# A change to a kernel

A Trainium2 kernel in raw Bass. Each change is traced through the code before it is run; then its result is given, and at the end why.

## The inputs

From the reference program:

~~~python
D_MODEL = 1024
BATCH = 1
SEQ = 512
DEPTH = 1
CHUNK = 64
Q_BLOCK = 128
FOX_HEADS = 8
FOX_HEAD_DIM = 64
FOX_WIDTH = FOX_HEADS * FOX_HEAD_DIM
GLA_HEADS = 4
GLA_KEY_DIM = 128
GLA_VAL_DIM = 256
GLA_QK_WIDTH = GLA_HEADS * GLA_KEY_DIM
GLA_V_WIDTH = GLA_HEADS * GLA_VAL_DIM
GLA_GATE_RANK = 16
GLA_GATE_TEMP = 16.0
GLA_NORM_EPS = 1e-5
PEER_HEADS = 8
PEER_N_KEYS = 128
PEER_N_EXPERTS = PEER_N_KEYS * PEER_N_KEYS
PEER_QUERY_DIM = 256
PEER_HALF = PEER_QUERY_DIM // 2
PEER_TOPK = 16
PEER_TOKEN_BLOCK = 128
ALPHA = (2.0 * DEPTH) ** 0.25
BETA = (8.0 * DEPTH) ** -0.25
LN_EPS = 1e-5
IN_SPLIT_SIZES = (FOX_WIDTH, FOX_WIDTH, FOX_WIDTH, FOX_HEADS,
                  GLA_QK_WIDTH, GLA_QK_WIDTH, GLA_V_WIDTH, GLA_V_WIDTH, GLA_GATE_RANK,
                  D_MODEL, D_MODEL)
IN_WIDTH = sum(IN_SPLIT_SIZES)
IN_SPLIT_POINTS = tuple(int(v) for v in np.cumsum(IN_SPLIT_SIZES)[:-1])
kernel_name = "hybrid_fox_gla_peer_block"
_drawn_inputs = setup_inputs
def setup_inputs(seed: int = 0) -> dict:
    key = jax.random.key(seed)
    ks = jax.random.split(key, 17)
    f32 = jnp.float32
    nrm = lambda k, shape: jax.random.normal(k, shape, f32)
    L = DEPTH
    return {
        "x": nrm(ks[0], (BATCH, SEQ, D_MODEL)),
        "w_in": nrm(ks[1], (L, D_MODEL, IN_WIDTH)) * D_MODEL ** -0.5,
        "fox_f_bias": 3.0 + 0.5 * nrm(ks[2], (L, FOX_HEADS)),
        "gla_gate_up": nrm(ks[3], (L, GLA_GATE_RANK, GLA_QK_WIDTH)) * GLA_GATE_RANK ** -0.5,
        "gla_gate_bias": 0.1 * nrm(ks[4], (L, GLA_QK_WIDTH)),
        "gla_norm_gain": 1.0 + 0.02 * nrm(ks[5], (L, GLA_HEADS, GLA_VAL_DIM)),
        "w_out_fox": nrm(ks[6], (L, FOX_WIDTH, D_MODEL)) * FOX_WIDTH ** -0.5,
        "w_out_gla": nrm(ks[7], (L, GLA_V_WIDTH, D_MODEL)) * GLA_V_WIDTH ** -0.5,
        "w_out": nrm(ks[8], (L, D_MODEL, D_MODEL)) * (D_MODEL ** -0.5 * BETA),
        "ln1_gain": 1.0 + 0.02 * nrm(ks[9], (L, D_MODEL)),
        "ln1_bias": 0.02 * nrm(ks[10], (L, D_MODEL)),
        "peer_w_query": nrm(ks[11], (L, D_MODEL, PEER_HEADS, PEER_QUERY_DIM)) * D_MODEL ** -0.5,
        "peer_sub_keys": nrm(ks[12], (L, PEER_HEADS, 2, PEER_N_KEYS, PEER_HALF)) * PEER_HALF ** -0.5,
        "peer_expert_u": nrm(ks[13], (L, PEER_N_EXPERTS, D_MODEL)) * D_MODEL ** -0.5,
        "peer_expert_v": nrm(ks[14], (L, PEER_N_EXPERTS, D_MODEL)) * BETA,
        "ln2_gain": 1.0 + 0.02 * nrm(ks[15], (L, D_MODEL)),
        "ln2_bias": 0.02 * nrm(ks[16], (L, D_MODEL)),
    }
def setup_inputs(seed=0):
    import zlib
    import numpy as np
    out = dict(_drawn_inputs(seed))
    spreads = {}
    factors = {'gla_norm_gain': 3.729, 'ln2_gain': 2.862, 'ln2_bias': 2.858}
    for name, (base, spread) in spreads.items():
        noise = np.random.default_rng([zlib.crc32(name.encode()), seed]).standard_normal(out[name].shape)
        drawn = base * np.exp(spread * noise) if base else spread * noise
        out[name] = __import__('jax').numpy.asarray(drawn.astype(out[name].dtype))
    for name, factor in factors.items():
        out[name] = (out[name] * factor).astype(out[name].dtype)
    return out
~~~

## The kernel

This version passes the check below. Parts that the changes do not touch are left out, as marked.

~~~python
from contextlib import ExitStack
import concourse.bass as bass
from concourse import mybir
ALU = mybir.AluOpType
ACT = mybir.ActivationFunctionType
AX = mybir.AxisListType
F32 = mybir.dt.float32
F32R = mybir.dt.float32r
BF16 = mybir.dt.bfloat16
U32 = mybir.dt.uint32
P = 128
D = 1024
S = 512
KC = D // P
TB = S // P
CHUNK = 64
NCH = S // CHUNK
FH, FD = 8, 64
# ... lines 19 to 37 left out
ND = S - P
# ... lines 39 to 58 left out
def build(nc, xT, x, mix_stream, fox_stream, small_w, fox_f_bias, gate_up, gate_bias, gla_gain,
          ln1_gain, ln1_bias, ln2_gain, ln2_bias, keysT, expert_uT, expert_v, out):
    gate_dram = nc.dram_tensor("gate_scratch", [NKEY, P, ND], F32, kind="Internal").ap()
    act_dram = nc.dram_tensor("activation_scratch", [NKEY, P, S], F32, kind="Internal").ap()
    with ExitStack() as ctx:
        origin = (nc.sbuf_base + 127) // 128 * 128
        ctx.enter_context(nc.sbuf_tensor("arena", [P, (411 * KIB // 2 + 128) // 4], F32))
        def at(name, shape, dt, kib):
            return nc.alloc_sbuf_tensor_at(name, shape, dt, offset=origin + int(kib * KIB))
# ... lines 68 to 70 left out
        x_hi = at("x_hi", [P, KC, S], F32R, 80)
        x_lo = at("x_lo", [P, KC, S], F32R, 96)
        Q = 112
        small_sb = at("small_sb", [P, KC, SMALL], F32, Q + 0)
        glrT = at("glrT", [GRANK + 1, S], F32, Q + 1.5)
        gate_up_sb = at("gate_up_sb", [GRANK + 1, GH * GK], F32, Q + 3.5)
        xT_raw = at("xT_raw", [P, KC, S], F32, Q + 48)
        f_hi = at("f_hi", [P, 4, S], F32R, Q + 0)
        f_lo = at("f_lo", [P, 4, S], F32R, Q + 8)
        fqT = at("fqT", [P, 4, S], F32, Q + 16)
        fkT = at("fkT", [P, 4, S], F32, Q + 24)
        fv = at("fv", [P, TB, 512], F32, Q + 32)
        kdec = at("kdec", [P, TB, 512], F32, Q + 40)
        gv = at("gv", [P, TB, D], F32, Q + 48)
        gqT = at("gqT", [P, GH, S], F32, Q + 64)
        la = at("la", [P, TB, 512], F32, Q + 72)
        probs = at("probs", [P, 4, S], F32, Q + 72)
        state = at("state", [P, 2, GH, GV], F32, Q + 16)
        o = at("o", [P, TB, D], F32, Q + 24)
        o_hi = at("o_hi", [P, KC, S], F32R, Q + 40)
        o_lo = at("o_lo", [P, KC, S], F32R, Q + 56)
        silu_a = at("silu_a", [P, TB, S], F32, Q + 72)
        sig_a = at("sig_a", [P, 2, S], F32, Q + 72)
        sig_b = at("sig_b", [P, 2, S], F32, Q + 76)
        m_hi = at("m_hi", [P, KC, S], F32R, Q + 16)
        m_lo_parts = [at("m_lo_a", [P, 4, S], F32R, Q + 32), at("m_lo_b", [P, 4, S], F32R, Q + 80 + 3)]
# ... lines 97 to 108 left out
        act = [at(f"act{i}", [P, UNIT, ND], F32, q) for i, q in enumerate((Q + 32, Q + 38, Q + 52))]
        wt_hi = at("wt_hi", [P, WT, ND], F32R, Q + 60)
        wt_lo = at("wt_lo", [P, WT, ND], F32R, Q + 67.5)
        ln_g2 = at("ln_g2", [P, D], F32, 80)
        ln_b2 = at("ln_b2", [P, D], F32, 84)
        E = Q + 80
        ident = at("ident", [P, P], F32, E)
        ident_b = at("ident_b", [P, P], BF16, E + 0.5)
        mask_b = at("mask_b", [P, P], BF16, E + 0.75)
# ... lines 118 to 127 stand in the diff
        logf2 = at("logf2", [FH, S], F32, E + 11)
        zero_row = at("zero_row", [FH, S], F32, Q + 72)
        tmp = at("tmp", [P, 2, S], F32, E + 9)
        pT = at("pT", [P, 2, S], F32, E + 9)
        top_v = at("top_v", [P, HP, TOPK], F32, E + 3)
        top_i = at("top_i", [P, HP, TOPK], U32, E + 4)
        top_if = at("top_if", [P, HP, TOPK], F32, E + 5)
        best = at("best", [P, PH, TOPK], F32, E + 6)
        pos = at("pos", [P, PH, TOPK], U32, E + 6.5)
        pos_i = at("pos_i", [P, 2, PH, TOPK], U32, E + 4)
        pos_f = at("pos_f", [P, 2, PH, TOPK], F32, E + 3)
        ijg = at("ijg", [P, 2, 3, P], F32, E + 7)
        aidx = at("aidx", [P, NPICK], U32, E + 10)
        zeros = at("zeros", [P, P], F32, E + 13)
        spare = at("spare", [P, P], F32, E + 10.5)
        eidx = at("eidx", [P, NPICK], U32, E + 0.5)
        weight = at("weight", [P, NPICK], F32, E + 1)
        act_out = [at("act_out_a", [P, S], F32, Q + 56), at("act_out_b", [P, S], F32, Q + 58)]
# ... lines 146 to 156 left out
        f_bias = tiny[0:FH, 224:225]
# ... lines 158 to 161 left out
        bank = [ctx.enter_context(nc.psum_tensor(f"bank{i}", [P, 512], F32)) for i in range(8)]
        fox_bank = [bank[0], bank[1]]
        fill_bank = [bank[2 if p % 2 == 0 else 7] for p in range(5 * TB)] + [bank[4], bank[5], bank[7], bank[6]]
        o_bank = [[bank[4], bank[5]], [bank[6], bank[3]]]
        def sem(name):
            return ctx.enter_context(nc.semaphore(name))
        landed = [sem(f"landed{i}") for i in range(STAGE)]
        hi_done, split_done, quarter_used = sem("hi_done"), sem("split_done"), sem("quarter_used")
        const_made, pool_step = sem("const_made"), sem("pool_step")
# ... lines 171 to 177 stand in the diff
        fill_done, fill_evac = sem("fill_done"), sem("fill_evac")
        fox_logits, fox_max, fox_exp, fox_norm = sem("fox_logits"), sem("fox_max"), sem("fox_exp"), sem("fox_norm")
        fox_turned, fox_pT, fox_pv, fox_hi, fox_split = sem("fox_turned"), sem("fox_pT"), sem("fox_pv"), sem("fox_hi"), sem("fox_split")
        kv_done, state_done, o_read, o_evac = sem("kv_done"), sem("state_done"), sem("o_read"), sem("o_evac")
        rms_sqrt, silu_ready, o_gated = sem("rms_sqrt"), sem("silu_ready"), sem("o_gated")
        wout_done = sem("wout_done")
        oT_done, oT_hi, oT_split = sem("oT_done"), sem("oT_hi"), sem("oT_split")
        sig_ready, merged, m_hi_done, m_split = sem("sig_ready"), sem("merged"), sem("m_hi_done"), sem("m_split")
        x_in, ln_var, ln_sqrt, x1_ready, acc_ready = sem("x_in"), sem("ln_var"), sem("ln_sqrt"), sem("x1_ready"), sem("acc_ready")
        x1T_done, x1T_hi, x1T_split = sem("x1T_done"), sem("x1T_hi"), sem("x1T_split")
        q_evac, keys_in = sem("q_evac"), sem("keys_in")
        sc_done, sc_evac = sem("sc_done"), sem("sc_evac")
        best_ready, gate_exp, eidx_ready = sem("best_ready"), sem("gate_exp"), sem("eidx_ready")
        zeros_made, zero_filled, scat_ready = sem("zeros_made"), sem("zero_filled"), sem("scat_ready")
        scattered = [sem(f"scattered{b}") for b in range(DENSE)]
        gathered = [sem(f"gathered{i}") for i in range(GATHER)]
        act_got = [sem(f"act_got{i}") for i in range(NPICK // CHUNK_PICKS)]
        picked, value_split = sem("picked"), sem("value_split")
        act_written = [sem("act_written_a"), sem("act_written_b")]
        gates_in = [sem(f"gates_in{i}") for i in range(UNITS_HELD)]
        act_in = [sem(f"act_in{i}") for i in range(UNITS_HELD)]
        gelu_done, wt_mul, wt_hi_done, wt_done = sem("gelu_done"), sem("wt_mul"), sem("wt_hi_done"), sem("wt_done")
        ffn_done = sem("ffn_done")
        ln2_in, ln2_var, ln2_sqrt, y_ready, y_out = sem("ln2_in"), sem("ln2_var"), sem("ln2_sqrt"), sem("y_ready"), sem("y_out")
        act_step, dve_step = sem("act_step"), sem("dve_step")
# ... lines 203 to 208 left out
        PT_UNITS = ["fq", "fk", "z", "fv", "sfx", "tot"]
        AUX = ["z", "sfx", "tot"]
        FILL = [("gk", r) for r in range(TB)] + [("gq", r) for r in range(TB)]
        FILL += [(name, r) for name in ("gv0", "gv1", "gg0", "gg1") for r in range(TB)]
        FILL_LAG = 2
        STREAMED = ["fq", "fk", "fv", "gk", "gq", "gv0", "gv1", "gg0", "gg1"]
# ... lines 215 to 220 left out
                    used += h % 2
                elif r == TB - 1:
                    used += 2
            return used
        def wait_fill(eng, p):
            name, r = FILL[p]
            if name == "gq":
                eng.wait_ge(quarter_used, first_fill + 4 + r + 1)
            elif r == TB - 1:
# ... lines 230 to 235 stand in the diff
            else:
                by_column = name in ("fq", "fk", "gq")
                eng.wait_ge(quarter_used, 4 * STREAMED.index(name) + (r + 1 if by_column else 4))
        def wait_split(eng, n):
            tile = n - first_expert
            if on_vector(tile):
                eng.wait_ge(value_split, sum(on_vector(k) for k in range(tile + 1)))
            else:
                eng.wait_ge(split_done, n + 1 - sum(on_vector(k) for k in range(tile + 1)))
        block = ctx.enter_context(nc.Block())
        @block.sync
        def _(sp):
# ... lines 248 to 253 left out
            def zero_fill(f):
                if f == 0:
                    sp.wait_ge(zeros_made, 1)
                u = NKEY * ND // P // FILLS
                cells = gate_dram.rearrange("i j t -> (i j t)").rearrange("(p n c) -> p n c", p=P, c=P)
                sp.dma_start(cells[:, u * f:u * f + u, :],
                             zeros[:].unsqueeze(1).broadcast_to([P, u, P])).then_inc(zero_filled, 16)
# ... lines 261 to 278 left out
            for t in range(TB):
                sp.wait_ge(y_ready, t + 1)
                sp.dma_start(out[t * P - P:t * P, :] if t else out[S - P:S, :], x1[:, t - 1, :] if t else acc0[:]).then_inc(y_out, 16)
            sp.wait_ge(y_out, 16 * TB)
        @block.gpsimd
        def _(pool):
            steps = [0]
            def step(ins):
                steps[0] += 1
                ins.then_inc(pool_step, 1)
                pool.wait_ge(pool_step, steps[0])
            step(nc.gpsimd.memset(ident[:], 0.0))
# ... lines 291 to 297 stand in the diff
            step(nc.gpsimd.affine_select(out=ident[:], in_=ident[:], compare_op=ALU.not_equal, fill=1.0, base=0,
                                         pattern=[[-1, P]], channel_multiplier=1))
            step(nc.gpsimd.affine_select(out=ident_b[:], in_=ident_b[:], compare_op=ALU.not_equal, fill=1.0, base=0,
                                         pattern=[[-1, P]], channel_multiplier=1))
            step(nc.gpsimd.affine_select(out=mask_b[:], in_=mask_b[:], compare_op=ALU.is_ge, fill=NEG, base=0,
                                         pattern=[[-1, P]], channel_multiplier=1))
            step(nc.gpsimd.affine_select(out=later[:], in_=later[:], compare_op=ALU.is_ge, fill=0.0, base=-1,
                                         pattern=[[-1, P]], channel_multiplier=1))
# ... lines 306 to 313 stand in the diff
            nc.gpsimd.iota(iota_n[:], pattern=[[1, NKEY]], base=0, channel_multiplier=0,
                           allow_small_or_imprecise_dtypes=True).then_inc(const_made, 1)
            def split_low(n, slot, width):
# ... lines 317 to 323 stand in the diff
            rows = expert_v.rearrange("e p c -> (e p) c")
            def gather_act(k):
                nc.gpsimd.indirect_dma_start(out=weight[:, k:k + 1], out_offset=None, in_=acts,
                                             in_offset=bass.IndirectOffsetOnAxis(ap=aidx[:, k:k + 1], axis=0)
                                             ).then_inc(act_got[k // CHUNK_PICKS], 16)
            def gather_row(k):
                if k >= GATHER:
                    pool.wait_ge(picked, 2 * (k - GATHER + 1))
                nc.gpsimd.indirect_dma_start(out=gat[:, k % GATHER, :], out_offset=None, in_=rows,
# ... lines 333 to 369 left out
        def _(pe):
            mm, tr = nc.tensor.matmul, nc.tensor.transpose
            def mm3(dst, l_hi, l_lo, r_hi, r_lo, first, last):
                mm(dst, l_lo, r_hi, start=first, stop=False)
                mm(dst, l_hi, r_lo, start=False, stop=False)
                return mm(dst, l_hi, r_hi, start=False, stop=last)
            quarter = [0]
            def columns(dst, a_hi, a_lo, kc=KC):
# ... lines 378 to 380 left out
                for k in range(kc):
                    c = slice(k * P, (k + 1) * P)
# ... lines 383 to 385 left out
            def rows(dsts, a_hi, a_lo):
                for q in range(4):
# ... lines 388 to 390 left out
                    for kk in range(2):
                        k = 2 * q + kk
                        c = slice(kk * 512, kk * 512 + 512)
                        for t in range(TB):
                            r = slice(t * P, (t + 1) * P)
# ... lines 396 to 401 left out
            for k in range(KC):
                if k % 2 == 0:
                    pe.wait_ge(xt_in[k // 2], 16)
                ins = mm(bank[7][0:SMALL, :], small_sb[:, k, :], xT_raw[:, k, :], start=(k == 0), stop=(k == KC - 1))
            ins.then_inc(small_done, 1)
            for u, name in enumerate(PT_UNITS):
                b = bank[4 * (u % 2):4 * (u % 2) + 4]
# ... lines 409 to 418 left out
                elif name == "z":
                    pe.wait_ge(gate_up_in, 32)
                    for t in range(TB):
                        mm(b[t][:], glrT[:, t * P:(t + 1) * P], gate_up_sb[:], start=True, stop=True).then_inc(aux_done, 1)
                elif name == "sfx":
                    pe.wait_ge(la_ready, TB)
                    pe.wait_ge(const_made, 1)
                    for t in range(TB):
                        mm(b[t][:], later[:], la[:, t, :], start=True, stop=True).then_inc(aux_done, 1)
                elif name == "tot":
                    for h in range(GH):
                        for t in range(TB):
                            ins = mm(b[h][:, 2 * t:2 * t + 2], la[:, t, h * GK:(h + 1) * GK], chunk_ind,
                                     start=True, stop=True)
                        ins.then_inc(aux_done, 1)
                else:
                    rows(b, x_hi, x_lo)
# ... lines 436 to 443 stand in the diff
                dst = fill_bank[p]
                opens = half == 0 and quarters[0] == 0
                if opens and 2 <= p < 2 + TB:
                    pe.wait_ge(kdec_ready, p - 1)
                elif opens and 2 + TB <= p < 5 * TB:
                    pe.wait_ge(fill_evac, p - 1 - TB)
                elif opens and p == 5 * TB + 2:
                    pe.wait_ge(fill_evac, 4 * TB)
                elif opens and p >= 5 * TB:
                    pe.wait_ge(o_evac, TB if p == 5 * TB + 3 else TB - 1)
                for k in [4 * half + q for q in quarters]:
                    if name == "gq":
                        n = first_fill + 4 + r
                        if k == 0:
                            pe.wait_ge(split_done, n + 1)
                        c = slice(k * P, (k + 1) * P)
                        ins = mm3(dst[:], w_hi[:, n % RING, c], w_lo[:, n % RING, c], x_hi[:, k, :], x_lo[:, k, :],
                                  k == 0, k == KC - 1)
                        if k == KC - 1:
                            ins.then_inc(quarter_used, 1)
                    else:
                        n = 4 * STREAMED.index(name) + k // 2
                        if r == 0 and k % 2 == 0:
                            pe.wait_ge(split_done, n + 1)
                        c, t = slice(k % 2 * 512, k % 2 * 512 + 512), slice(r * P, (r + 1) * P)
                        ins = mm3(dst[:], x_hi[:, k, t], x_lo[:, k, t], w_hi[:, n % RING, c], w_lo[:, n % RING, c],
                                  k == 0, k == KC - 1)
                        if r == TB - 1 and k % 2 == 1:
# ... lines 472 to 515 stand in the diff
                if c == 1:
                    pe.wait_ge(fox_split, 4)
                for h in range(GH):
                    if c < NCH:
                        fill(NS + c, [h])
                        t, p0 = c // 2, CHUNK * (c % 2)
                        if c == 0 and h == 0:
                            pe.wait_ge(fill_evac, 3 * TB)
                        if 4 * c + h >= 2:
                            pe.wait_ge(state_done, 4 * c + h - 1)
                        mm(bank[h % 2][:, 0:GV], kdec[p0:p0 + CHUNK, t, h * GK:(h + 1) * GK],
                           gv[p0:p0 + CHUNK, t, h * GV:(h + 1) * GV], start=True, stop=True).then_inc(kv_done, 1)
                    if c >= 1:
                        r = c - 1
                        t, p0 = r // 2, CHUNK * (r % 2)
# ... lines 531 to 533 left out
                        mm(o_bank[t % 2][h // 2][p0:p0 + CHUNK, (h % 2) * GV:(h % 2 + 1) * GV],
                           gqT[:, h, r * CHUNK:(r + 1) * CHUNK], state[:, r % 2, h, :], start=True, stop=True).then_inc(o_read, 1)
            for i in range(2 * 5 * TB, 2 * len(FILL)):
                fill(i)
            quarter[0] += 24
            for v in range(KC):
                if v % 4 == 0:
                    pe.wait_ge(o_gated, v + 4)
                for t in range(TB):
                    ins = tr(bank[v][:, t * P:(t + 1) * P], o[:, t, v * P:(v + 1) * P], ident[:])
                ins.then_inc(oT_done, 1)
            for d in range(KC):
                b = bank[4 * (d % 2):4 * (d % 2) + 4]
# ... lines 547 to 556 left out
            def turn_x1(t):
                pe.wait_ge(x1_ready, t + 1)
                for half in range(2):
                    for j in range(4):
                        k = 4 * half + j
                        ins = tr(bank[2 * t + half][:, j * P:(j + 1) * P], x1[:, t, k * P:(k + 1) * P], ident[:])
                    ins.then_inc(x1T_done, 1)
            pe.wait_ge(merged, KC - 1)
            for t in range(TB):
                r = slice(t * P, (t + 1) * P)
                for half in range(2):
                    for k in range(KC):
# ... lines 569 to 572 left out
                        c = slice(k % 2 * 512, k % 2 * 512 + 512)
                        ins = mm3(bank[2 * t + half][:], m_hi[:, k, r], m_lo_parts[k // 4][:, k % 4, r],
# ... lines 575 to 584 left out
            for c in range(HP):
                if c >= 4:
                    pe.wait_ge(q_evac, c - 3)
                columns(bank[4 + c % 4][:], x_hi, x_lo)
            pe.wait_ge(q_evac, HP)
            pe.wait_ge(keys_in, 16)
            def key_scores(t):
                for g in range(4):
                    if t >= 1:
                        pe.wait_ge(sc_evac, 4 * (t - 1) + g + 1)
                    for j in range(4):
                        hp = 4 * g + j
                        ins = mm(bank[4 + g][:, j * P:(j + 1) * P], qT[:, t, hp, :], keys[:, hp, :],
                                 start=True, stop=True)
                    ins.then_inc(sc_done, 1)
            def score_tile(tile):
# ... lines 601 to 605 left out
                for c in range(KC):
                    w = slice(c * P, (c + 1) * P)
                    ins = mm3(bank[tile % 2][:], w_hi[:, s, w], w_lo[:, s, w], x_hi[:, c, :], x_lo[:, c, :],
# ... lines 609 to 615 left out
            def value_part(v, b, half):
                n = first_value + v
                s, w = n % RING, v % WT
                r, c = slice((b - 1) * P, b * P), slice(half * 512, half * 512 + 512)
                return mm3(bank[2 * b + half][:], wt_hi[:, w, r], wt_lo[:, w, r], w_hi[:, s, c], w_lo[:, s, c],
# ... lines 621 to 637 left out
        def _(sc):
            act_f = nc.scalar.activation
            steps = [0]
            def step(ins):
                steps[0] += 1
                ins.then_inc(act_step, 1)
                sc.wait_ge(act_step, steps[0])
            next_hi = [0]
            def round_quarter(n, slot, width, land, free):
# ... lines 647 to 649 left out
                act_f(w_hi[:, slot, 0:width], stage[:, slot % STAGE, 0:width], ACT.Copy).then_inc(hi_done, 1)
# ... lines 651 to 660 left out
            for k in range(KC):
                if k % 2 == 0:
                    sc.wait_ge(xt_in[k // 2], 16)
                if k == 4:
                    ahead(0)
                act_f(x_hi[:, k, :], xT_raw[:, k, :], ACT.Copy).then_inc(xt_hi, 1)
            ahead(3)
            sc.wait_ge(const_made, 1)
            sc.wait_ge(small_done, 1)
            act_f(glrT[0:GRANK, :], bank[7][32:32 + GRANK, :], ACT.Copy).then_inc(glr_ready, 1)
            sc.wait_ge(bias_in, 16)
            step(act_f(logf[:], bank[7][0:FH, :], ACT.Identity, bias=f_bias))
# ... lines 673 to 680 stand in the diff
                    ahead(seen + 5 + (r if name in ("fq", "fk") else 0 if name in AUX else 3))
                    wait_product(sc, name, r)
                    if name == "fq":
                        if r == 0:
                            sc.wait_ge(xt_split, KC)
                        act_f(fqT[:, r, :], b[:], ACT.Copy, scale=FD ** -0.5).then_inc(proj_evac, 1)
                    elif name == "fk":
                        act_f(fkT[:, r, :], b[:], ACT.Copy).then_inc(proj_evac, 1)
                    elif name == "fv":
                        act_f(fv[:, r, :], b[:], ACT.Copy).then_inc(proj_evac, 1)
                    elif name == "z":
                        if r == 0:
                            sc.wait_ge(cum_ready, 1)
                        if r >= 2:
                            sc.wait_ge(la_ready, r - 1)
                        step(act_f(la[:, r, :], b[:], ACT.Copy))
# ... lines 697 to 699 left out
                    elif name == "sfx":
# ... lines 701 to 705 left out
            NS = FH * TB
            def evac_fill(p):
                name, r = FILL[p]
                wait_fill(sc, p)
                if name == "gq":
                    act_f(gqT[:, r, :], fill_bank[p][:], ACT.Copy, scale=GK ** -0.5).then_inc(fill_evac, 1)
                elif name == "gg0":
                    act_f(silu_a[:, r, :], fill_bank[p][:], ACT.Silu).then_inc(fill_evac, 1)
                else:
                    c = 512 * (name == "gv1")
                    if p == 2 * TB:
                        sc.wait_ge(xt_split, KC)
# ... lines 718 to 736 stand in the diff
                ahead(first_fill + fill_quarters_used(min(max(done, 0), NS)) + 7)
                if i >= 5 and (i - 5) % 8 == 7:
                    c = (i - 5) // 8
                    sc.wait_ge(fox_pv, i - 4)
                    act_f(f_hi[:, c, :], bank[5 + c % 2][:], ACT.Copy).then_inc(fox_hi, 1)
            sc.dma_start(gla_gain_sb[:], gla_gain.broadcast_to([P, D])).then_inc(gla_gain_in, 16)
            for t in range(TB):
                ahead(first_fill + fill_quarters_used(NS + 2 * t + 1) + 7)
                evac_fill(4 * TB + t)
# ... lines 746 to 748 left out
                for half in range(2):
                    b = o_bank[t % 2][half]
                    act_f(o[:, t, half * 512:half * 512 + 512], b[:], ACT.Copy)
# ... lines 752 to 764 left out
            for v in range(KC):
                sc.wait_ge(oT_done, v + 1)
                act_f(o_hi[:, v, :], bank[v][:], ACT.Copy).then_inc(oT_hi, 1)
            def round_merged(d):
                sc.wait_ge(merged, d + 1)
                act_f(m_hi[:, d, :], sig_b[:, d % 2, :], ACT.Copy).then_inc(m_hi_done, 1)
            for d in range(KC):
                b = bank[4 * (d % 2):4 * (d % 2) + 4]
# ... lines 773 to 790 left out
            sc.dma_start(ln_g1[:], ln1_gain.broadcast_to([P, D])).then_inc(gain_in, 16)
            sc.dma_start(ln_b1[:], ln1_bias.broadcast_to([P, D])).then_inc(gain_in, 16)
            def round_x1(t):
                for half in range(2):
                    sc.wait_ge(x1T_done, 2 * t + half + 1)
                    act_f(x_hi[:, 4 * half:4 * half + 4, t * P:(t + 1) * P],
                          bank[2 * t + half][:].rearrange("p (k t) -> p k t", k=4), ACT.Copy).then_inc(x1T_hi, 1)
# ... lines 798 to 804 left out
            for c in range(HP):
                ahead(first_query + c + 5)
                sc.wait_ge(quarter_used, first_query + c + 1)
                act_f(qT[:, :, c, :], bank[4 + c % 4][:].rearrange("p (t n) -> p t n", t=TB), ACT.Copy).then_inc(q_evac, 1)
            for t in range(TB):
                for g in range(4):
                    sc.wait_ge(sc_done, 4 * t + g + 1)
                    act_f(score[t][:, 4 * g:4 * g + 4, :],
                          bank[4 + g][:].rearrange("p (a n) -> p a n", a=4), ACT.Copy).then_inc(sc_evac, 1)
# ... lines 814 to 816 left out
            def gelu_tile(t):
# ... lines 818 to 820 left out
                act_f(act_out[t % 2][:], bank[t % 2][:], ACT.Gelu).then_inc(gelu_done, 1)
# ... lines 822 to 835 left out
            def round_weight(v):
# ... lines 837 to 839 left out
                act_f(wt_hi[:, v % WT, :], act[v // UNIT % UNITS_HELD][:, v % UNIT, :], ACT.Copy).then_inc(wt_hi_done, 1)
# ... lines 841 to 855 left out
            for half in range(2):
                act_f(bank[half][:], x1[:, DENSE, half * 512:half * 512 + 512], ACT.Copy, scale=ALPHA).then_inc(acc_ready, 1)
# ... lines 858 to 860 left out
            for v in range(1, NKEY):
# ... lines 862 to 868 left out
                if v == LN_FIRST:
                    sc.wait_ge(picked, 2 * NPICK)
                    sc.dma_start(ln_g2[:], ln2_gain.broadcast_to([P, D])).then_inc(ln2_in, 16)
                    sc.dma_start(ln_b2[:], ln2_bias.broadcast_to([P, D])).then_inc(ln2_in, 16)
# ... lines 873 to 877 left out
        def _(dve):
            v = nc.vector
            steps = [0]
            def step(ins):
                steps[0] += 1
                ins.then_inc(dve_step, 1)
                dve.wait_ge(dve_step, steps[0])
            for k in range(KC):
                dve.wait_ge(xt_hi, k + 1)
                v.tensor_tensor(x_lo[:, k, :], xT_raw[:, k, :], x_hi[:, k, :], ALU.subtract).then_inc(xt_split, 1)
            step(v.memset(zero_row[:], 0.0))
# ... lines 889 to 896 stand in the diff
                                       op0=ALU.min, op1=ALU.subtract).then_inc(la_ready, 1)
# ... lines 898 to 904 stand in the diff
                if done % 2 == 0 and 0 <= done // 2 - 1 < TB:
                    r = done // 2 - 1
                    dve.wait_ge(proj_evac, 4 * PT_UNITS.index("sfx") + r + 1)
                    wait_fill(dve, r)
# ... lines 909 to 915 stand in the diff
                                    ALU.mult).then_inc(fox_norm, 1)
                if i >= 5 and (i - 5) % 8 == 7:
                    c = (i - 5) // 8
                    dve.wait_ge(fox_hi, c + 1)
                    v.tensor_tensor(f_lo[:, c, :], bank[5 + c % 2][:], f_hi[:, c, :], ALU.subtract).then_inc(fox_split, 1)
            for c in range(NCH):
                for h in range(GH):
                    kv = bank[h % 2][:, 0:GV]
                    dve.wait_ge(kv_done, 4 * c + h + 1)
# ... lines 925 to 936 left out
            for t in range(TB):
                for h in range(GH):
                    c = slice(h * GV, (h + 1) * GV)
# ... lines 940 to 942 left out
            for r in range(8):
                half, t = divmod(r, TB)
                c = slice(half * 512, half * 512 + 512)
# ... lines 946 to 952 left out
            for k in range(KC):
                dve.wait_ge(oT_hi, k + 1)
                v.tensor_tensor(o_lo[:, k, :], bank[k][:], o_hi[:, k, :], ALU.subtract).then_inc(oT_split, 1)
            def split_merged(d):
                dve.wait_ge(m_hi_done, d + 1)
                v.tensor_tensor(m_lo_parts[d // 4][:, d % 4, :], sig_b[:, d % 2, :], m_hi[:, d, :],
                                ALU.subtract).then_inc(m_split, 1)
            for d in range(KC):
                b = bank[4 * (d % 2):4 * (d % 2) + 4]
# ... lines 962 to 974 left out
            def norm_apply(src, t, gain, bias, var, sqrt, done):
                dve.wait_ge(var, t + 1)
                v.scalar_tensor_tensor(out=src, in0=src, scalar=mv[:, t, 0:1], in1=gain[:],
                                       op0=ALU.subtract, op1=ALU.mult)
# ... lines 979 to 982 left out
            def split_x1(t):
                for half in range(2):
                    dve.wait_ge(x1T_hi, 2 * t + half + 1)
                    k = slice(4 * half, 4 * half + 4)
                    v.tensor_tensor(x_lo[:, k, t * P:(t + 1) * P], bank[2 * t + half][:].rearrange("p (k t) -> p k t", k=4),
                                    x_hi[:, k, t * P:(t + 1) * P], ALU.subtract).then_inc(x1T_split, 1)
            dve.wait_ge(x_in, 16)
            dve.wait_ge(gain_in, 32)
            for t in range(TB):
                for half in range(2):
# ... lines 993 to 996 left out
                    c = slice(half * 512, half * 512 + 512)
                    ins = v.scalar_tensor_tensor(out=x1[:, t, c], in0=x1[:, t, c], scalar=ALPHA, in1=bank[2 * t + half][:],
# ... lines 999 to 1007 left out
            def add_pick(k):
                dve.wait_ge(gathered[k % GATHER], 16 * (k // GATHER + 1))
                for half in range(2):
                    c = slice(half * 512, half * 512 + 512)
                    if k >= 1:
                        dve.wait_ge(picked, 2 * k - 1 + half)
                    v.scalar_tensor_tensor(out=acc0[:, c] if k == NPICK - 1 else bank[half][:], in0=gat[:, k % GATHER, c],
                                           scalar=weight[:, k:k + 1], in1=bank[half][:],
                                           op0=ALU.mult, op1=ALU.add).then_inc(picked, 1)
            def weigh_picks(c):
                r = slice(c * CHUNK_PICKS, (c + 1) * CHUNK_PICKS)
# ... lines 1019 to 1021 left out
            def split_value(tile):
                n = first_expert + tile
                dve.wait_ge(hi_done, n + 1)
                v.tensor_tensor(w_lo[:, n % RING, :], stage[:, n % STAGE, :], w_hi[:, n % RING, :],
                                ALU.subtract).then_inc(value_split, 1)
# ... lines 1027 to 1054 left out
            def first_level(t):
# ... lines 1056 to 1059 left out
                step(v.tensor_tensor(
                    cand[:].rearrange("p h (a b) -> p h a b", a=TOPK),
                    tv[:, :, 0, :].unsqueeze(3).broadcast_to(square), tv[:, :, 1, :].unsqueeze(2).broadcast_to(square), ALU.add))
                passed(3.4)
            def second_level(t):
                top16(best, pos, cand, PH)
                v.tensor_tensor(ijg[:, t % 2, 2, :].rearrange("p (h k) -> p h k", h=PH), best[:],
                                best[:, :, 0:1].broadcast_to(heads), ALU.subtract).then_inc(best_ready, 1)
            def decode(t):
# ... lines 1069 to 1073 left out
                for a in range(2):
                    ins = v.tensor_tensor(eq, pos_f[:, a, :, :].unsqueeze(3).broadcast_to(square),
                                          iota_n[:, 0:TOPK].unsqueeze(1).unsqueeze(1).broadcast_to(square), ALU.is_equal)
                    step(ins)
                    passed(2.5)
                    ins = v.tensor_tensor(eq, eq, ti[:, :, a, :].unsqueeze(2).broadcast_to(square), ALU.mult)
# ... lines 1080 to 1084 left out
            def finish_gates(t):
# ... lines 1086 to 1089 left out
                share = grec.unsqueeze(2).broadcast_to(heads)
                dst = g0 if t == DENSE else scat_gate[:, t, :]
                step(v.tensor_tensor(dst.rearrange("p (h k) -> p h k", h=PH), gx, share, ALU.mult))
            def add_earlier_heads(t):
                work = cand[:].rearrange("p h n -> p (h n)")
                for h in range(1, PH):
                    n, own = h * TOPK, slice(h * TOPK, (h + 1) * TOPK)
                    grid = [P, TOPK, n]
                    same = work[:, 0:TOPK * n].rearrange("p (k l) -> p k l", k=TOPK)
                    step(v.tensor_tensor(same, spare[:, own].unsqueeze(2).broadcast_to(grid),
                                         spare[:, 0:n].unsqueeze(1).broadcast_to(grid), ALU.is_equal))
                    step(v.tensor_tensor(same, same, scat_gate[:, t, 0:n].unsqueeze(1).broadcast_to(grid), ALU.mult))
# ... lines 1102 to 1112 left out
            for t in range(TB):
# ... lines 1114 to 1121 left out
                else:
                    v.tensor_copy(eidx[:], spare[:])
                    cells(aidx[:], t, S).then_inc(eidx_ready, 1)
# ... lines 1125 to 1127 left out
            def weigh(w):
                u, k = divmod(w, UNIT)
# ... lines 1130 to 1134 left out
            def weight_low(w):
                dve.wait_ge(wt_hi_done, w + 1)
                v.tensor_tensor(wt_lo[:, w % WT, :], act[w // UNIT % UNITS_HELD][:, w % UNIT, :], wt_hi[:, w % WT, :],
                                ALU.subtract).then_inc(wt_done, 1)
# ... lines 1139 to 1160 left out
            for t in range(1, TB):
                for half in range(2):
                    c = slice(half * 512, half * 512 + 512)
                    dve.wait_ge(ffn_done, 2 * (t - 1) + half + 1)
                    ins = v.scalar_tensor_tensor(out=x1[:, t - 1, c], in0=x1[:, t - 1, c], scalar=ALPHA, in1=bank[2 * t + half][:],
# ... lines 1166 to 1169 left out
def kernel(**inputs):
# ... lines 1171 to 1177 left out
    widths = [512, 512, 512, FH, GH * GK, GH * GK, D, D, GRANK, D, D]
    at = [sum(widths[:i]) for i in range(len(widths))]
    fq, fk, fv, ff, gq, gk, gv, gg, glr, mga, mgb = [w_in[:, a:a + n] for a, n in zip(at, widths)]
# ... lines 1181 to 1186 left out
    quarters += [rows(fv, 0, q) for q in range(4)] + [rows(gk, 0, q) for q in range(4)]
# ... lines 1188 to 1195 left out
    arrays = {
        "xT": x.reshape(S, KC, P).transpose(2, 1, 0),
        "x": x.reshape(S, D),
# ... lines 1199 to 1215 left out
    out = nc.dram_tensor("out_0", (S, D), F32, kind="ExternalOutput").ap()
    build(nc, out=out, **args)
    r = run_bass_kernel_spmd(nc, [{f"in_{k}": a for k, a in arrays.items()}], core_ids=[0])
    return r.results[0]["out_0"].reshape(1, S, D)
~~~

## The check

Each version is built for the chip and then run in the instruction-level simulator with its race detector on. The run must end, and the outputs must be finite and agree with the reference within bounds. A version can fail by a data race, a semaphore race, a deadlock, NaN or inf, wrong values, a read of memory that it has not written, or a refusal by the build. The simulator fills memory that was never written with NaN and refuses most reads of bytes that still belong to an earlier tile.

## Change 1, to the kernel above

~~~diff
--- before.py
+++ after.py
@@ -118,10 +118,9 @@
         later = at("later", [P, P], F32, E + 1)
         iota_n = at("iota_n", [P, NKEY], F32, E + 1.5)
         tiny = at("tiny", [P, 256], F32, E + 2)
-        head_sel_raw = at("head_sel_raw", [FH, FH, P], F32, Q + 8)
-        head_sel = at("head_sel", [FH, FH, P], F32R, E + 3)
-        cum_hi = at("cum_hi", [FH, S], F32R, Q + 6)
-        cum_lo = at("cum_lo", [FH, S], F32R, Q + 14)
+        head_sel_raw = at("head_sel_raw", [P, FH, P], F32, Q + 8)
+        head_sel = at("head_sel", [P, FH, P], F32R, E + 3)
+        cum_parts = at("cum_parts", [P, S], F32R, Q + 6)
         gla_gain_sb = at("gla_gain_sb", [P, D], F32, E + 3)
         cum = at("cum", [FH, S], F32, E + 7)
         logf = at("logf", [FH, S], F32, E + 9)
@@ -171,7 +170,7 @@
         xt_in = [sem(f"xt_in{i}") for i in range(4)]
         small_in, gate_up_in, bias_in, gla_gain_in, gain_in = sem("small_in"), sem("gate_up_in"), sem("bias_in"), sem("gla_gain_in"), sem("gain_in")
         xt_hi, xt_split = sem("xt_hi"), sem("xt_split")
-        sel_ready = sem("sel_ready")
+        sel_made, sel_ready = sem("sel_made"), sem("sel_ready")
         small_done, glr_ready, ff_ready, cum_ready = sem("small_done"), sem("glr_ready"), sem("ff_ready"), sem("cum_ready")
         aux_done, proj_evac = sem("aux_done"), sem("proj_evac")
         la_ready, kdec_ready = sem("la_ready"), sem("kdec_ready")
@@ -230,6 +229,9 @@
                 eng.wait_ge(quarter_used, 4 * STREAMED.index(name) + 4)
             else:
                 eng.wait_ge(fill_done, sum(q != "gq" and rr < TB - 1 for q, rr in FILL[:p + 1]))
+        def fox_at(i):
+            c, j = divmod(i, 2 * TB)
+            return 2 * c + j % 2, j // 2
         def wait_product(eng, name, r):
             if name in AUX:
                 eng.wait_ge(aux_done, 4 * AUX.index(name) + r + 1)
@@ -291,7 +293,6 @@
             step(nc.gpsimd.memset(ident_b[:], 0.0))
             step(nc.gpsimd.memset(mask_b[:], 0.0))
             step(nc.gpsimd.memset(later[:], 1.0))
-            step(nc.gpsimd.memset(head_sel_raw[:], 0.0))
             step(nc.gpsimd.memset(glrT[:], 1.0))
             step(nc.gpsimd.memset(chunk_ind, 0.0))
             step(nc.gpsimd.memset(eps_col, EPS))
@@ -306,8 +307,6 @@
             step(nc.gpsimd.memset(later[CHUNK:P, 0:CHUNK], 0.0))
             step(nc.gpsimd.memset(chunk_ind[0:CHUNK, 0:1], 1.0))
             step(nc.gpsimd.memset(chunk_ind[CHUNK:P, 1:2], 1.0))
-            step(nc.gpsimd.affine_select(out=head_sel_raw[:], in_=head_sel_raw[:], compare_op=ALU.not_equal, fill=-1.0, base=0,
-                                         pattern=[[-1, FH], [0, P]], channel_multiplier=1))
             nc.gpsimd.memset(zeros[:], 0.0).then_inc(zeros_made, 1)
             step(nc.gpsimd.iota(token[:], pattern=[[0, 1]], base=0, channel_multiplier=1,
                                 allow_small_or_imprecise_dtypes=True))
@@ -317,7 +316,17 @@
                 pool.wait_ge(hi_done, n + 1)
                 nc.gpsimd.tensor_tensor(w_lo[:, slot, 0:width], stage[:, slot % STAGE, 0:width],
                                         w_hi[:, slot, 0:width], ALU.subtract).then_inc(split_done, 1)
+            def make_head_sel():
+                step(nc.gpsimd.memset(head_sel_raw[:], 0.0))
+                for q in range(4):
+                    ins = nc.gpsimd.affine_select(out=head_sel_raw[:], in_=head_sel_raw[:], compare_op=ALU.not_equal,
+                                                  fill=-1.0, base=-32 * q, pattern=[[-1, FH], [0, P]], channel_multiplier=1)
+                    if q < 3:
+                        step(ins)
+                ins.then_inc(sel_made, 1)
             for n in range(first_expert):
+                if n == 6:
+                    make_head_sel()
                 fox = first_merge <= n < first_wout and (n - first_merge) % 4 == 3
                 split_low(n, n % RING, 512 if fox else QW)
             acts = act_dram.rearrange("i j (t o) -> (i j t) o", o=1)
@@ -436,8 +445,6 @@
             NS = FH * TB
             assert 8 * TB == NS
             pe.wait_ge(proj_evac, 4 * PT_UNITS.index("sfx") + 3)
-            def place(h):
-                return 64 * (h % 2), h // 2
             def fill(i, quarters=range(4)):
                 p, half = divmod(i, 2)
                 name, r = FILL[p]
@@ -472,44 +479,53 @@
                             ins.then_inc(quarter_used, 1)
                         elif r < TB - 1 and k == KC - 1:
                             ins.then_inc(fill_done, 1)
-            for i in range(NS + 4):
-                if FILL_LAG <= i < NS + FILL_LAG:
-                    fill(i - FILL_LAG)
+            def logits(i):
+                h, qb = fox_at(i)
+                c, w = h // 2, (qb + 1) * P
+                pair = [(fox_bank[a], slice(64 * a, 64 * a + 64), h + a) for a in range(2)]
+                for L, r, head in pair:
+                    mm(L[:, 0:w], fqT[r, c, qb * P:w], fkT[r, c, 0:w], start=True, stop=False)
+                for L, r, head in pair:
+                    mm(L[:, 0:w], head_sel[r, head, :], cum_parts[r, 0:w], start=False, stop=False)
+                for L, r, head in pair:
+                    mm(L[:, qb * P:w], ident_b[:], mask_b[:], start=False, stop=True).then_inc(fox_logits, 1)
+            def turn_probs(s):
+                h, qb = fox_at(s)
+                pe.wait_ge(fox_norm, s + 1)
+                if s >= 2:
+                    pe.wait_ge(fox_pT, s - 1)
+                for kb in range(qb + 1):
+                    ins = tr(bank[3 + s % 2][:, kb * P:(kb + 1) * P], probs[:, s % 4, kb * P:(kb + 1) * P], ident[:])
+                ins.then_inc(fox_turned, 1)
+            def values(s):
+                h, qb = fox_at(s)
+                c = h // 2
+                pe.wait_ge(fox_pT, s + 2)
+                if qb == 0 and c >= 2:
+                    pe.wait_ge(fox_split, c - 1)
+                for kb in range(qb + 1):
+                    for a in range(2):
+                        ins = mm(bank[5 + c % 2][64 * a:64 * a + 64, qb * P:(qb + 1) * P],
+                                 fv[:, kb, (h + a) * FD:(h + a + 1) * FD],
+                                 pT[:, (s + a) % 2, kb * P:(kb + 1) * P], start=(kb == 0), stop=(kb == qb))
+                ins.then_inc(fox_pv, 2)
+            for i in range(0, NS + 4, 2):
+                for j in range(2):
+                    if FILL_LAG <= i + j < NS + FILL_LAG:
+                        fill(i + j - FILL_LAG)
                 if i == 0:
                     pe.wait_ge(proj_evac, 4 * len(PT_UNITS))
                     pe.wait_ge(cum_ready, 1)
                     pe.wait_ge(sel_ready, 1)
+                if i >= 4:
+                    values(i - 4)
                 if i < NS:
-                    h, qb = divmod(i, TB)
-                    p0, c = place(h)
-                    w = (qb + 1) * P
                     if i >= 2:
-                        pe.wait_ge(fox_exp, i - 1)
-                    L = fox_bank[i % 2]
-                    mm(L[:, 0:w], fqT[p0:p0 + 64, c, qb * P:w], fkT[p0:p0 + 64, c, 0:w], start=True, stop=False)
-                    mm(L[:, qb * P:w], ident_b[:], mask_b[:], start=False, stop=False)
-                    mm(L[:, 0:w], head_sel[:, h, :], cum_lo[:, 0:w], start=False, stop=False)
-                    mm(L[:, 0:w], head_sel[:, h, :], cum_hi[:, 0:w], start=False, stop=True).then_inc(fox_logits, 1)
-                if 3 <= i < NS + 3:
-                    s = i - 3
-                    h, qb = divmod(s, TB)
-                    pe.wait_ge(fox_norm, s + 1)
-                    if s >= 2:
-                        pe.wait_ge(fox_pT, s - 1)
-                    for kb in range(qb + 1):
-                        ins = tr(bank[3 + s % 2][:, kb * P:(kb + 1) * P], probs[:, s % 4, kb * P:(kb + 1) * P], ident[:])
-                    ins.then_inc(fox_turned, 1)
-                if i >= 4:
-                    s = i - 4
-                    h, qb = divmod(s, TB)
-                    p0, c = place(h)
-                    pe.wait_ge(fox_pT, s + 1)
-                    if h % 2 == 0 and qb == 0 and c >= 2:
-                        pe.wait_ge(fox_split, c - 1)
-                    for kb in range(qb + 1):
-                        ins = mm(bank[5 + c % 2][p0:p0 + 64, qb * P:(qb + 1) * P], fv[:, kb, h * FD:(h + 1) * FD],
-                                 pT[:, s % 2, kb * P:(kb + 1) * P], start=(kb == 0), stop=(kb == qb))
-                    ins.then_inc(fox_pv, 1)
+                        pe.wait_ge(fox_exp, i)
+                    logits(i)
+                if 2 <= i < NS + 2:
+                    turn_probs(i - 2)
+                    turn_probs(i - 1)
             pe.wait_ge(kdec_ready, TB)
             pe.wait_ge(fox_pT, NS)
             for c in range(NCH + 1):
@@ -673,8 +689,10 @@
             step(act_f(logf2[:], logf[:], ACT.Abs))
             step(act_f(logf2[:], logf2[:], ACT.Exp, scale=-1.0))
             act_f(logf2[:], logf2[:], ACT.Ln, bias=1.0).then_inc(ff_ready, 1)
-            act_f(head_sel[:], head_sel_raw[:], ACT.Copy).then_inc(sel_ready, 1)
             for u, name in enumerate(PT_UNITS):
+                if name == "sfx":
+                    sc.wait_ge(sel_made, 1)
+                    act_f(head_sel[:], head_sel_raw[:], ACT.Copy).then_inc(sel_ready, 1)
                 for r in range(4):
                     b = bank[4 * (u % 2) + r]
                     seen = 4 * sum(x not in AUX for x in PT_UNITS[:u])
@@ -718,19 +736,19 @@
                     act_f(gv[:, r, c:c + 512], fill_bank[p][:], ACT.Copy).then_inc(fill_evac, 1)
             for i in range(NS + 5):
                 if i < NS:
-                    w = (i % TB + 1) * P
+                    w = (fox_at(i)[1] + 1) * P
                     sc.wait_ge(fox_max, i + 1)
                     if i >= 4:
                         sc.wait_ge(fox_turned, i - 3)
                     act_f(probs[:, i % 4, 0:w], fox_bank[i % 2][:, 0:w], ACT.Exp, bias=negmax[:, i:i + 1],
                           accum_out=psums[:, i:i + 1]).then_inc(fox_exp, 1)
-                if 3 <= i < NS + 3:
-                    s = i - 3
-                    w = (s % TB + 1) * P
-                    sc.wait_ge(fox_turned, s + 1)
-                    if s >= 2:
-                        sc.wait_ge(fox_pv, s - 1)
-                    act_f(pT[:, s % 2, 0:w], bank[3 + s % 2][:, 0:w], ACT.Copy).then_inc(fox_pT, 1)
+                if i % 2 == 1 and 3 <= i < NS + 2:
+                    for s in (i - 3, i - 2):
+                        w = (fox_at(s)[1] + 1) * P
+                        sc.wait_ge(fox_turned, s + 1)
+                        if s >= 2:
+                            sc.wait_ge(fox_pv, s - 1)
+                        act_f(pT[:, s % 2, 0:w], bank[3 + s % 2][:, 0:w], ACT.Copy).then_inc(fox_pT, 1)
                 done = i - FILL_LAG
                 if done % 2 == 0 and TB <= done // 2 - 1 < 4 * TB:
                     evac_fill(done // 2 - 1)
@@ -889,8 +907,12 @@
             dve.wait_ge(ff_ready, 1)
             step(v.scalar_tensor_tensor(out=logf[:], in0=logf[:], scalar=0.0, in1=logf2[:], op0=ALU.min, op1=ALU.subtract))
             step(v.tensor_tensor_scan(cum[:], logf[:], zero_row[:], 0.0, ALU.add, ALU.add))
-            step(v.tensor_copy(cum_hi[:], cum[:]))
-            v.tensor_tensor(cum_lo[:], cum[:], cum_hi[:], ALU.subtract).then_inc(cum_ready, 1)
+            dve.wait_ge(zeros_made, 1)
+            step(v.tensor_copy(cum_parts[:].rearrange("p (n c) -> p n c", c=P), zeros[:].unsqueeze(1).broadcast_to([P, S // P, P])))
+            v.tensor_copy(cum_parts[64:64 + FH, :], cum[:])
+            step(v.tensor_copy(cum_parts[0:FH, :], cum[:]))
+            v.tensor_tensor(cum_parts[96:96 + FH, :], cum[:], cum_parts[0:FH, :], ALU.subtract)
+            v.tensor_tensor(cum_parts[32:32 + FH, :], cum[:], cum_parts[0:FH, :], ALU.subtract).then_inc(cum_ready, 1)
             for r in range(TB):
                 dve.wait_ge(proj_evac, 8 + r + 1)
                 v.scalar_tensor_tensor(out=la[:, r, :], in0=la[:, r, :], scalar=0.0, in1=tmp[:, r % 2, :],
@@ -898,7 +920,7 @@
             NS = FH * TB
             for i in range(NS + 5):
                 if i < NS:
-                    w = (i % TB + 1) * P
+                    w = (fox_at(i)[1] + 1) * P
                     dve.wait_ge(fox_logits, i + 1)
                     v.tensor_reduce(negmax[:, i:i + 1], fox_bank[i % 2][:, 0:w], AX.X, ALU.max, negate=True).then_inc(fox_max, 1)
                 done = i - FILL_LAG
@@ -909,7 +931,7 @@
                     v.tensor_tensor(kdec[:, r, :], fill_bank[r][:], kdec[:, r, :], ALU.mult).then_inc(kdec_ready, 1)
                 if 1 <= i < NS + 1:
                     s = i - 1
-                    w = (s % TB + 1) * P
+                    w = (fox_at(s)[1] + 1) * P
                     dve.wait_ge(fox_exp, s + 1)
                     step(v.reciprocal(recips[:, s:s + 1], psums[:, s:s + 1]))
                     v.tensor_scalar(probs[:, s % 4, 0:w], probs[:, s % 4, 0:w], recips[:, s:s + 1], None,
~~~

### Trace

1. The diff, in order:
   - Buffers: `head_sel_raw` and `head_sel` grow from 8 to 128 partitions. `cum_hi`/`cum_lo` become `cum_parts` [128, 512] at Q+6.
   - `sel_made` is new, and so is `fox_at(i)`, which pairs two heads per query block.
   - Pool: the selector is built in `make_head_sel` at n == 6.
   - PE: the fox loop steps by two through `logits`, `turn_probs` and `values`. `fox_pv` rises by 2.
   - ACT: the `head_sel` copy moves to "sfx", and pT is copied in pairs at odd i.
   - DVE: `cum_parts` is zeroed and filled in four row groups. Widths come from `fox_at`.

2. Space and lifetimes.
   - `cum_parts` is 512*4 = 2 KiB, Q+6 to Q+8. `gate_up_sb` ends at Q+5.5.
   - `f_hi` covers Q+0 to Q+8, so `f_hi[:, 3]` is the same bytes. It is written at ACT i=36 after `sc.wait_ge(fox_pv, i - 4)` = 32, when every logits matmul has finished.
   - `head_sel_raw` is 8*128*4 = 4 KiB, Q+8 to Q+12, beneath `f_lo[:, 0:2]`. The first `f_lo` write follows `fox_hi`, which lies behind logits that waited on `sel_ready`.
   - `head_sel` is E+3 to E+7, between `tiny` (ends E+3) and `cum` (E+7). `gla_gain_sb` is loaded on ACT's queue after the i=36 wait.
   - None of the printed buffers live at that time meets the added partitions.

3. Is the selector right on every row? The expression is p - 32q - f, filled with -1 where it is zero. Rows h, 32+h, 64+h and 96+h get -1 for head h, with zeros elsewhere from the memset. The memset and first three selects go through `step`; the fourth increments `sel_made`. ACT waits `sel_made` 1 before its copy, and PE waits `sel_ready` 1. Every byte read was written.

4. `cum_parts` on DVE.
   - The zero copy reads `zeros` after `zeros_made` 1, which the Pool memset sets; shapes are [128, 4, 128] on both sides. It is stepped, so later overwrites follow it.
   - Rows 64..71 and 0..7 take the rounded cum, the latter stepped. Rows 96..103 and 32..39 take cum minus rows 0..7.
   - Both tensor inputs start at partition 0, so the Trainium skill's rule on VectorE inputs starting in different quadrants is not touched. Outputs start at 64, 96 and 32, each 8 partitions long.
   - Two writes carry no increment; the last one raises `cum_ready`. The Trainium skill's PSUM page calls the VectorE queue strict FIFO, so the final completion stands behind them.
   - Rows 0..63 dotted with the selector give -(hi + lo), as do rows 64..127. The bias equals the old one.

5. Logits. For i=0, `fox_at` gives head 0, qb 0; i=1 gives head 1, qb 0. For i=10: c=1, j=2, head 2, qb 1; i=11 gives head 3. `fox_bank[a]` matches the readers' `fox_bank[i % 2]`. Operands for a=1 all start at partition 64. Row tiles 0 and 64 write different banks, so no cross-row-tile bank conflict arises between the pair. The final mask matmul covers only columns qb*P to w with `stop=True`; columns below were never given a stop. The skill states that `last_mm` has no observable effect on hardware, so on the chip the values stand.

6. Values. `bank[5 + c % 2]` holds two open groups at once, partitions 0..63 and 64..127. Does the second start clear the first's bits? The zero region is bank by written quadrants: quadrants 0-1 against 2-3. They are independent. Head (h+a) reads `pT[:, (s + a) % 2]`, and s is even, so the slot is a.

7. `ins.then_inc(fox_pv, 2)` sits on a matmul. The skill's constraint list says compute semaphores increment by 1, and every other printed matmul increment is 1. Could this be refused? The printed text names no error for it. The counts are consistent: ACT waits s-1, so s=2 wants 1 and s=3 wants 2, both met by 2; the final wait of 32 equals 16 pairs. Whether the builder encodes an add of 2 is unproved and remains a risk. Since the increment is on the last a=1 matmul, and matmuls complete in program order, it covers both heads.

8. Deadlock, first trips.
   - PE i=0: logits 0,1. ACT exp 0,1 after `fox_max`.
   - PE i=2: fill 0,1; `fox_exp` 2; logits 2,3; turn 0 and 1 want `fox_norm` 1, 2. DVE i=2 supplies norm 2 after max 2, already fed.
   - ACT i=3: exp 3, then pT 0,1 on `fox_turned` 1, 2.
   - PE i=4: values wants `fox_pT` 2, met; `fox_exp` 4, met; logits 4,5; turn 3 wants `fox_norm` 4, from DVE i=4, whose max wants logits 4, issued before the turn.
   - ACT i=5: exp 5 wants `fox_turned` 2; pT 2,3 want `fox_turned` 4 and `fox_pv` 2, both met.

9. Middle and last.
   - PE i=12: `fox_exp` 12 from ACT i=11. ACT i=12 wants `fox_pv` 8; values(6) at PE i=10 gives it. DVE then gets `fox_hi` 1.
   - PE i=20: values(16), c=2, wants `fox_split` 1, met at DVE i=12.
   - PE i=32: turns 30, 31. ACT i=33 copies pT 30, 31, and PE i=34 runs values(30), bringing `fox_pv` to 32.

10. Fill timing moves: `fill(i-1)` now runs at PE iteration i.
    - p=2 at i=6 wants `kdec_ready` 1 from DVE i=4, whose logits came at PE i=4. p=6 at i=14 wants `fill_evac` 1 from ACT i=12, which needs only PE i=12.
    - Weights: before PE i, ACT can finish i-1, preparing to used(i-3)+7. For p=8 (i=18), used(15)=7, giving 14 against 12 needed. For p=12, 10+7=17 against 16. Enough.

11. Pool at n=6: `make_head_sel` waits on nothing outside Pool. ACT reaches "sfx" only after fv is evacuated, which needs Pool past n=6, and rounding of quarters 0..5 comes before or during fq. No cycle forms.

12. Slot reuse: exp i waits `fox_turned` i-3, freeing `probs[i % 4]`. Turn s waits `fox_pT` s-1, freeing `bank[3 + s % 2]`. Logits i waits `fox_exp` i, freeing both logits banks, since exp itself waited for max.

13. Weighing: no certain fault emerged. The riskiest new access is the pair of interleaved accumulation groups in one bank, closed by their disjoint quadrants through `[64 * a:64 * a + 64, ...]`; the increment of 2 is the main remaining doubt, as a build refusal. The forecast is a pass.

Verdict before the run: it passes the check (chance of passing: 77 in 100).

### Result

The version passed the check. It also gave the right result on a Trainium2 chip.

## Why change 1 passed

A near version failed with a data race:

~~~text
PsumBankConflict: PSUM bank conflict (core 0): PE WRITE(bank0) and the earlier PE WRITE(bank0) both use PSUM bank 0, partitions 0-31, and nothing orders them: the earlier instruction is PE instruction #325 and engine PE is only synchronized with PE instructions through #320. PSUM collision: two Tensor Engine matmuls from different row tiles (stationary operands at SBUF partitions 0 and 64, tiling mode 64x128) write the same PSUM bank quadrant (partitions 0-127 and 0-127) without ordering. The PE array runs different row tiles of one tiling mode concurrently; on trn2 this is NRT error 1004 (PSUM_COLLISION) at 4 or more fp32 columns per matmul and silently wrong sums at 1-2 columns.
[cut]
~~~

From that version to this one:

~~~diff
--- before.py
+++ after.py
@@ -489,8 +489,5 @@
                     mm(L[:, 0:w], head_sel[r, head, :], cum_parts[r, 0:w], start=False, stop=False)
                 for L, r, head in pair:
-                    mm(L[:, qb * P:w], ident_b[r, :], mask_b[r, :], start=False, stop=False)
-                for L, r, head in pair:
-                    other = slice(64 - r.start, 128 - r.start)
-                    mm(L[:, qb * P:w], ident_b[other, :], mask_b[other, :], start=False, stop=True).then_inc(fox_logits, 1)
+                    mm(L[:, qb * P:w], ident_b[:], mask_b[:], start=False, stop=True).then_inc(fox_logits, 1)
             def turn_probs(s):
                 h, qb = fox_at(s)
~~~

The easiest place to break is `logits`. It runs heads h and h+1 together on row tiles 0 and 64: `fqT[r, c, ...]` and `head_sel[r, head, :]` use 64 partitions, and `fox_bank[a]` gives each row tile its own bank. The mask must be added to both banks. This version does it with `mm(L[:, qb * P:w], ident_b[:], mask_b[:], start=False, stop=True)`, a stationary operand of all 128 partitions and so not a second 64-row tile.

The near version split that matmul into `ident_b[r, :]` and `ident_b[other, :]`, where `other = slice(64 - r.start, 128 - r.start)`. For a=0 the second half sits at partition 64 while earlier matmuls into the same `L` sat at partition 0. The message reports exactly that: bank 0, stationary operands at partitions 0 and 64, tiling mode 64x128. Within `logits` only the `other` half for a=0 writes bank 0 from partition 64, so it is one of the pair, against a matmul from partition 0; the message gives only instruction #325, not lines.

The deciding rule is in the message and on the PSUM page: TensorE writes from different row tiles of one tiling mode must not hit one bank and quadrant at the same time, and queue order does not prevent it. The chip run confirms the passing version; no chip run of the near version is shown.

The trace in hindsight. The forecast was right. Step 5 decided it: "Row tiles 0 and 64 write different banks". That covers the first two matmuls of each head, but the step then looked only at the mask matmul's columns and stop flag. It never said that the mask is kept safe by its full 128-partition operand, so the real risk was half closed. One sentence of step 5 is too broad: "Operands for a=1 all start at partition 64" holds for the `fqT` and `head_sel` matmuls, but the mask matmul's `ident_b[:]` and `mask_b[:]` start at partition 0. Step 10's "14 against 12" and "17 against 16" rest partly on left-out lines, among them the start of `fill_quarters_used`. Step 7's doubt over `then_inc(fox_pv, 2)` is settled: the build, the simulator and the chip all accepted it.

To carry over. When a change packs matmuls into 64-row tiles, list for each PSUM bank every matmul that writes it and its stationary start partition: different row tiles of one tiling mode need separate banks or quadrants, or an ordering.
